# A change to a kernel

A Trainium2 kernel in raw Bass. Each change is traced through the code before it is run; then its result is given, and at the end why.

## The inputs

From the reference program:

~~~python
D_MODEL = 2048
BATCH = 1
SEQ = 256
DEPTH = 1
CTX_LEN = 256
GRID_W = 64
N_BRANCH = 4
BRANCH_W = D_MODEL // N_BRANCH
GROUP_W = 128
N_GROUPS = BRANCH_W // GROUP_W
N_IN_SLICES = 8
IN_W = N_IN_SLICES * BRANCH_W
POOL_WINDOWS = (2, 4, 8, 16)
CHUNK = 128
CONV_W = 4
LRU_C = 8.0
NA_HEADS = N_GROUPS
NA_HEAD_DIM = GROUP_W
NA_WIN_R = 8
NA_WIN_C = 16
D_FF = -(-(8 * D_MODEL) // (3 * 256)) * 256
EPS = 1e-6
NEG_INF = -1e30
kernel_name = "hybrid_pool_sgu_rglru_natten_gated_merge"
_drawn_inputs = setup_inputs
def setup_inputs(seed: int = 0) -> dict:
    key = jax.random.key(seed)
    ks = jax.random.split(key, 32)
    f32 = jnp.float32
    D = D_MODEL
    def nrm(k, shape, std):
        return jax.random.normal(k, shape, f32) * std
    a_c = jax.random.uniform(ks[21], (DEPTH, 2, BRANCH_W), f32, 0.9, 0.999)
    a_base = a_c ** (1.0 / LRU_C)
    return {
        "x": nrm(ks[0], (BATCH, SEQ, D), 1.0),
        "c": nrm(ks[1], (BATCH, D), 1.0),
        "ctx": nrm(ks[2], (BATCH, CTX_LEN, D), 1.0),
        "c_ctx": nrm(ks[3], (D,), 1.0),
        "w_mod": nrm(ks[4], (DEPTH, D, 6 * D), 0.5 * D ** -0.5),
        "b_mod": nrm(ks[5], (DEPTH, 6 * D), 0.02),
        "g_mix": 1.0 + nrm(ks[6], (DEPTH, D), 0.02),
        "g_ffn": 1.0 + nrm(ks[7], (DEPTH, D), 0.02),
        "g_final": 1.0 + nrm(ks[8], (D,), 0.02),
        "w_in": nrm(ks[9], (DEPTH, D, IN_W), D ** -0.5),
        "w_pool": nrm(ks[10], (DEPTH, N_GROUPS, GROUP_W, GROUP_W), GROUP_W ** -0.5),
        "pool_scale": 1.0 + nrm(ks[11], (DEPTH, BRANCH_W), 0.1),
        "gmlp_ln_g": 1.0 + nrm(ks[12], (DEPTH, BRANCH_W), 0.02),
        "w_sp": nrm(ks[13], (DEPTH, N_GROUPS, CHUNK, CHUNK), CHUNK ** -0.5),
        "b_sp": 1.0 + nrm(ks[14], (DEPTH, N_GROUPS, CHUNK), 0.1),
        "conv_w": nrm(ks[15], (DEPTH, CONV_W, BRANCH_W), CONV_W ** -0.5),
        "conv_b": nrm(ks[16], (DEPTH, BRANCH_W), 0.02),
        "w_rg": nrm(ks[17], (DEPTH, 2, N_GROUPS, GROUP_W, GROUP_W), GROUP_W ** -0.5),
        "b_rg": nrm(ks[18], (DEPTH, 2, BRANCH_W), 0.1),
        "w_ig": nrm(ks[19], (DEPTH, 2, N_GROUPS, GROUP_W, GROUP_W), GROUP_W ** -0.5),
        "b_ig": nrm(ks[20], (DEPTH, 2, BRANCH_W), 0.1),
        "lru_lam": jnp.log(a_base) - jnp.log1p(-a_base),
        "rpb": nrm(ks[22], (DEPTH, NA_HEADS, 2 * NA_WIN_R - 1, 2 * NA_WIN_C - 1), 0.1),
        "w_branch": nrm(ks[23], (DEPTH, N_BRANCH, BRANCH_W, D), BRANCH_W ** -0.5),
        "w_gate": nrm(ks[24], (DEPTH, D, N_BRANCH, D), D ** -0.5),
        "w_out": nrm(ks[25], (DEPTH, D, D), D ** -0.5),
        "w_ffn_gate": nrm(ks[26], (DEPTH, D, D_FF), D ** -0.5),
        "w_ffn_up": nrm(ks[27], (DEPTH, D, D_FF), D ** -0.5),
        "w_ffn_down": nrm(ks[28], (DEPTH, D_FF, D), D_FF ** -0.5),
    }
def setup_inputs(seed=0):
    import zlib
    import numpy as np
    out = dict(_drawn_inputs(seed))
    spreads = {}
    factors = {'g_mix': 5.79,
     'g_ffn': 33.597,
     'g_final': 23.021,
     'pool_scale': 14.576,
     'gmlp_ln_g': 67.16,
     'b_sp': 14.015,
     'b_rg': 23.971,
     'b_ig': 20.673,
     'rpb': 200.0,
     'conv_b': 10.387}
    for name, (base, spread) in spreads.items():
        noise = np.random.default_rng([zlib.crc32(name.encode()), seed]).standard_normal(out[name].shape)
        drawn = base * np.exp(spread * noise) if base else spread * noise
        out[name] = __import__('jax').numpy.asarray(drawn.astype(out[name].dtype))
    for name, factor in factors.items():
        out[name] = (out[name] * factor).astype(out[name].dtype)
    return out
~~~

## The kernel

This version passes the check below. Parts that the changes do not touch are left out, as marked.

~~~python
from contextlib import ExitStack
import numpy as np
import concourse.bass as bass
from concourse import mybir
F32 = mybir.dt.float32
F32R = mybir.dt.float32r
ALU = mybir.AluOpType
ACT = mybir.ActivationFunctionType
AX_X = mybir.AxisListType.X
P = 128
D = 2048
T = 256
KT = D // P
BW = 512
# ... lines 15 to 48 left out
FFN0 = OUT0 + 4 * 8
# ... lines 50 to 55 left out
PA_BMOD, PA_GMIX, PA_GFFN = 0, 96, 112
PB_PS, PB_CW, PB_CB, PB_BR, PB_BI, PB_LAM = 0, 4, 20, 24, 32, 40
# ... lines 58 to 71 left out
    def did(self, ins):
        ins.then_inc(self.sem, 1)
        self.n += 1
        return ins
    def wait(self, back=0):
        n = self.n - back
        self.eng.wait_ge(self.sem, n if self.i is None else n + self.i * self.per)
# ... lines 79 to 85 left out
def build(nc, x, c, ctx, c_ctx, w_mod, b_mod, g_mix, g_ffn, g_final, w_in, w_pool, pool_scale,
# ... lines 87 to 89 left out
    with ctxs:
# ... lines 91 to 109 left out
        CST = sb("CST", [P, CST_N])
        IDENT = CST[:, 0:P]
        PA = sb("PA", [P, P])
        PB = sb("PB", [P, PB_N])
        MC1 = sb("MC1", [P, 2 * KT, 2])
        A1 = sb("A1", [P, KT, 2])
        MC2 = sb("MC2", [P, 4 * KT])
        A2 = sb("A2", [P, KT])
        EPSC = sb("EPSC", [P, 1])
        ST = sb("ST", [P, 64])
# ... lines 120 to 122 left out
        ATT = sb("ATT", [P, 8704])
        XT = ATT[:, 0:8192].rearrange("p (s k t) -> p s k t", s=2, k=KT)
        PAROW = ATT[:, 8192:8320]
# ... lines 126 to 136 left out
        SG = ATT[:, 4096:5120]
        TG = ATT[:, 5120:6144]
        HD = ATT[:, 6144:7168]
        with nc.sbuf_tensor("BRR", [P, 12896], F32R) as BRR:
            pass
        BR = sb("BR", [P, 12896])
# ... lines 143 to 169 left out
        XM = BR[:, 0:4096].rearrange("p (s n) -> p s n", s=2)
        HF = BR[:, 4096:8192].rearrange("p (k t) -> p k t", k=KT)
# ... lines 172 to 177 left out
        DG = ATT[:, 7168:7424].rearrange("p (s n) -> p s n", s=2)
        GROW = (MR[:, 0, :], MR[:, 1, :], ACCM[:, 0, :], ACCM[:, 1, :])
        GROWS = (MR.rearrange("p s e -> p (s e)"), ACCM.rearrange("p s e -> p (s e)"))
        GFB = BR[:, 10368:12416]
        ONES = BRR[:, 10240:10240 + P]
# ... lines 183 to 192 stand in the diff
            slots = [RAWX[:, j, :] for j in range(3)] + [MR.rearrange("p s e -> p (s e)"), ACCM.rearrange("p s e -> p (s e)")]
            slots += [BR[:, j * PC:(j + 1) * PC] for j in range(4)]
            return slots[p % MOD_RING]
        def flat(ap):
            return ap.rearrange("p (b e) -> p b e", b=2)
# ... lines 198 to 204 left out
        S = {}
        def s(name):
            if name not in S:
                S[name] = sem(name)
            return S[name]
# ... lines 210 to 218 left out
        def _(sp):
# ... lines 220 to 238 left out
            tokens = (ctx[0, 0:P, :], ctx[0, P:T, :], x[0, 0:P, :], x[0, P:T, :])
            for k in range(4):
                sp.dma_start(XTOK[:, k, :], tokens[k]).then_inc(s(f"tokens{k}"), 16)
# ... lines 242 to 297 left out
        def _(pool):
            rows = [(PAROW, 0, b_mod[0].rearrange("(a n) -> a n", n=P)),
# ... lines 300 to 307 left out
]
# ... lines 309 to 321 left out
            for half in range(2):
                for h in range(NB):
                    src = bass.AP(toeplitz.tensor, (h * NDR + 1 - half) * GRID * PITCH + GRID - 1,
                                  [[PITCH - 1, GRID], [GRID * PITCH, 6], [1, GRID]])
                    pool.dma_start(TB[half * GRID:(half + 1) * GRID, h, :, :], src).then_inc(s("tb_in"), 16)
# ... lines 327 to 350 left out
            for t in range(2):
                pool.dma_start(XM[:, t, :], x[0, t * P:(t + 1) * P, :]).then_inc(s("x_again"), 16)
# ... lines 353 to 358 left out
            pool.wait_ge(s("xm_new"), 5)
            gate_bias(5 * D)
        @block.scalar
        def _(act):
# ... lines 363 to 455 left out
            def gate(f, n, b):
# ... lines 457 to 465 left out
                act.activation(flat(S4[:, n, :]), pair(b), ACT.Sigmoid).then_inc(s("gate_read"), 1)
            def straight(w):
# ... lines 468 to 473 left out
                if w == STARTED:
# ... lines 475 to 477 left out
                    act.activation(LRC[:, 1, :], LRC[:, 0, :], ACT.Exp, scale=-1.0).then_inc(s("explam"), 1)
# ... lines 479 to 482 left out
                if w == 55:
                    act.wait_ge(s("v_stats"), 1)
                    act.activation(ST[:, 32:34], ST[:, 28:32].rearrange("p (t e) -> p t e", e=2)[:, :, 1], ACT.Sqrt,
                                   bias=EPSC[:, 0:1]).then_inc(s("v_std"), 1)
                for half, w0 in enumerate((ATT_A, ATT_B)):
                    if w == w0 + 4:
                        for u in range(4):
                            act.wait_ge(s("row_max"), 4 * half + u + 1)
                            act.activation(PR[:, u, :], ps[:, 4 + u, :], ACT.Exp, bias=ST[:, 8 + u:9 + u],
                                           accum_out=ST[:, 12 + u:13 + u]).then_inc(s("exps"), 1)
                    if w == w0 + 11:
                        for u in range(4):
                            act.wait_ge(s("p_turned"), 4 * half + u + 1)
                            if half:
                                act.wait_ge(s("att_av"), 2)
                            act.activation(PT[:, u // 2, :, u % 2 * P:u % 2 * P + P],
                                           ps[:, 4 + u, :].rearrange("p (j t) -> p j t", j=4), ACT.Copy).then_inc(s("pt"), 1)
                    if w == w0 + 16:
                        for hh in range(2):
                            act.wait_ge(s("att_av"), 2 * half + hh + 1)
                            act.wait_ge(used, 8 * 3 + 8 + 4)
                            act.activation(Y[:, 12 + 2 * half + hh, 0, :], ps[:, 4 + 2 * hh, 0:T], ACT.Copy).then_inc(s("att_hi"), 1)
                if w == SMALL_MM + 4:
                    act.wait_ge(s("pool_mm"), 1)
                    for g in range(G4):
                        act.activation(Y[:, g, 0, :], ps[:, 4 + g // 2, g % 2 * T:g % 2 * T + T], ACT.Copy,
                                       scale=PB[:, PB_PS + g:PB_PS + g + 1]).then_inc(s("pool_hi"), 1)
                if w == SMALL_MM + 5:
                    act.wait_ge(s("sgu_float"), 1)
                    act.activation(Y[:, 4:8, 0, :], YF, ACT.Copy).then_inc(s("sgu_hi"), 1)
                if w in LRU_SPLIT_AT:
# ... lines 514 to 516 left out
                    act.activation(GATES_HI[:, g], GATES[:, g], ACT.Copy).then_inc(s("gates_hi"), 1)
                if w + 2 in LRU_AT:
# ... lines 519 to 524 left out
                    act.activation(ZH, Z[:, g % 2, :], ACT.Copy).then_inc(s("conv_hi"), 1)
                if w == 70:
                    act.wait_ge(s("gelu_arg"), 1)
                    act.activation(S4[:, 3, :], S4[:, 3, :], ACT.Sigmoid, scale=2.0 * (2.0 / np.pi) ** 0.5).then_inc(s("gelu_sig"), 1)
                for g in range(G4):
                    if w in (LRU_AT[g] + 5, LRU_AT[g] + 6):
                        for d in (w - LRU_AT[g] - 5,):
# ... lines 532 to 538 left out
                            act.activation(LT[:, d, 3, :], ps[:, 4 + 2 * d, :], ACT.Sigmoid, bias=PB[:, PB_BR + col:PB_BR + col + 1]).then_inc(s("lru_r"), 1)
                            act.activation(LT[:, d, 1, :], ps[:, 5 + 2 * d, :], ACT.Sigmoid, bias=PB[:, PB_BI + col:PB_BI + col + 1]).then_inc(s("lru_i"), 1)
                    if w in (LRU_AT[g] + 6, LRU_AT[g] + 7):
                        for d in (w - LRU_AT[g] - 6,):
# ... lines 543 to 545 left out
                            act.activation(LT[:, d, 2, :], LT[:, d, 3, :], ACT.Tanh, scale=LRC[:, 6, col:col + 1]).then_inc(s("lru_t"), 1)
                            act.activation(LT[:, d, 3, :], LT[:, d, 3, :], ACT.Exp, scale=LRC[:, 7, col:col + 1]).then_inc(s("lru_e"), 1)
                    if w in (LRU_AT[g] + 8, LRU_AT[g] + 9):
                        for d in (w - LRU_AT[g] - 8,):
                            act.wait_ge(s("lru_t"), 2 * g + d + 1)
                            act.activation(LT[:, d, 2, :], LT[:, d, 2, :], ACT.Sqrt).then_inc(s("lru_s"), 1)
                    if w == LRU_AT[g] + 13:
                        act.wait_ge(s("lru_float"), g + 1)
                        act.activation(Y[:, 8 + g, 0, :], HS, ACT.Copy).then_inc(s("lru_hi"), 1)
# ... lines 555 to 559 left out
            def merged(f):
                src = pair(6).rearrange("p b e -> p (b e)") if f == 3 else MG[:, f, :]
                return src.rearrange("p (k t) -> p k t", k=4)
            def merged_high(f):
# ... lines 564 to 568 left out
                act.activation(HX[:, 4 * f:4 * f + 4, 0, :], merged(f), ACT.Copy).then_inc(s("mg_hi"), 1)
            def mixed_block(f):
                for w in range(BLK):
# ... lines 572 to 575 left out
                    if w == MG_TURN_AT + 5:
                        act.wait_ge(s("mg_turned"), f)
                        act.activation(MG[:, bass.ds(f - 1, 1), :].rearrange("p o (b e) -> p (o b) e", b=2), pair(6), ACT.Copy)\
# ... lines 579 to 584 left out
            def square(n):
                act.wait_ge(s("xm_new"), n + 1)
                for t in range(2):
                    if n or t:
                        act.wait_ge(s("sq"), 2 * n + t)
                    act.activation(JUNK, XM[:, t, n * BW:(n + 1) * BW], ACT.Square,
                                   accum_out=ST[:, 16 + 4 * t + n:17 + 4 * t + n]).then_inc(s("sq"), 1)
            def sums_high(g, n, src, groups):
                act.wait_ge(s("mod_used"), groups * KT + 2)
# ... lines 594 to 599 stand in the diff
                    high((OUT0 + 8 * n) // 4, j)
                    if w < 3:
                        sums_high(0, w, ACCB[:, w, :], 11)
                    if w == 24:
                        sums_high(0, 3, ACCB[:, 0, :], 12)
                    if w == 5:
# ... lines 606 to 626 stand in the diff
                if w == 2:
                    act.wait_ge(s("gate1_spread"), 1)
                act.activation(AHEAD_HI[w], RAW[:, w, :], ACT.Copy).then_inc(hi_done, 1)
            def high_behind(w):
                act.wait_ge(landed[w % RING], FFN0 // 4 * 16 + 32)
                act.wait_ge(used, FFN0 + w - 3)
                act.activation(HI[:, w % RING, :], RAW[:, w % RING, :], ACT.Copy).then_inc(hi_done, 1)
            act.activation(ST[:, 62:63], EPSC[:, 0:1], ACT.Sqrt)
            for w in range(4):
                high_ahead(w)
# ... lines 637 to 656 stand in the diff
            h2_high(10)
            high(FFN0 // 4, 9)
            h2_high(11)
            high(FFN0 // 4, 10)
            high(FFN0 // 4, 11)
            def ffn_gate(m, last):
# ... lines 663 to 672 stand in the diff
            with act.Fori(1, FC - 1) as m:
                base = LOOP0 - 24 + m * 24
                for w in range(24):
# ... lines 676 to 690 left out
            for i in range(8):
                n, t = i // 2, i % 2
                at = 4 * t + n if n < 3 else 12 + t
                if i == 6:
                    act.activation(ST[:, 63:64], EPSC[:, 0:1], ACT.Sqrt)
                act.wait_ge(s("xf_new"), n + 1 if n < 3 else 4 + t)
                if i:
                    act.wait_ge(s("sqf"), i)
# ... lines 699 to 708 stand in the diff
        def _(dve):
            own = Own(dve, own_v)
            tt, ts, stt = dve.tensor_tensor, dve.tensor_scalar, dve.scalar_tensor_tensor
            def low(p, j):
                dve.wait_ge(hi_done, p + 1)
                tt(LO[:, j % RING, :], RAW[:, j % RING, :], HI[:, j % RING, :], ALU.subtract).then_inc(lo_done, 1)
# ... lines 715 to 726 left out
            own.did(dve.reduce_sum(PICK, IDENT.rearrange("p (g j) -> p j g", g=4)[:, 0:4, :], AX_X)); own.wait()
# ... lines 728 to 734 left out
            def mod1_columns(ch):
                dve.wait_ge(s("mod1_turned"), ch + 1)
                n, k = CW // P, ch * CW // P
                sums = ps[:, 7, 64 + 4 * k:64 + 4 * (k + n)].rearrange("p (k w) -> p k w", w=4)
                for part in range(2):
                    k0 = (1 - part) * KT + k
                    bias = PA[:, PA_BMOD + k0:PA_BMOD + k0 + n]
                    own.did(tt(MC1[:, k0:k0 + n, :], sums[:, :, 2 * part:2 * part + 2],
                               bias.unsqueeze(2).to_broadcast([P, n, 2]), ALU.add))
                own.wait()
                stt(A1[:, k:k + n, :], MC1[:, KT + k:KT + k + n, :], 1.0,
                    PA[:, PA_GMIX + k:PA_GMIX + k + n].unsqueeze(2).to_broadcast([P, n, 2]), ALU.add, ALU.mult)\
# ... lines 747 to 770 left out
            for k in range(4):
                dve.wait_ge(s("rms"), k + 1)
                own.did(dve.reciprocal(ST[:, 4 + k:5 + k], ST[:, 4 + k:5 + k])); own.wait()
                ts(XTOK[:, k, :], XTOK[:, k, :], ST[:, 4 + k:5 + k], None, ALU.mult).then_inc(s("rows_scaled"), 1)
# ... lines 775 to 814 left out
            def mod_columns(g, bank):
                dve.wait_ge(s("mod_turned"), g + 1)
                sums = MC2[:, bass.ds(g * 4, 4)]
                own.did(dve.reduce_sum(sums, ps[:, bank, :].rearrange("p (k n) -> p k n", k=4), AX_X))
                own.wait()
                tt(sums, sums, PA[:, bass.ds(g * 4 + 48, 4)], ALU.add).then_inc(s("mod_read"), 1)
            def straight(w):
# ... lines 822 to 827 left out
                if w == 27:
# ... lines 829 to 832 left out
                    tt(VAL[:, 2:4, :], pair(4), values[:, 2:4, :], ALU.add).then_inc(s("values_set"), 1)
# ... lines 834 to 840 left out
                if w == 36:
                    dve.wait_ge(s("explam"), 1)
                    own.did(ts(LRC[:, 2, :], LRC[:, 1, :], 2.0, None, ALU.add)); own.wait()
                    own.did(dve.reciprocal(LRC[:, 2, :], LRC[:, 2, :])); own.wait()
                    own.did(tt(LRC[:, 2, :], LRC[:, 2, :], LRC[:, 1, :], ALU.mult)); own.wait()
                    own.did(tt(LRC[:, 3, :], LRC[:, 2, :], LRC[:, 2, :], ALU.mult)); own.wait()
                    own.did(ts(LRC[:, 4, :], LRC[:, 3, :], 1.0 / 17, 1.0 / 15, ALU.mult, ALU.add)); own.wait()
                    for d in (13, 11, 9, 7, 5, 3, 1):
                        own.did(tt(LRC[:, 4, :], LRC[:, 4, :], LRC[:, 3, :], ALU.mult)); own.wait()
                        own.did(ts(LRC[:, 4, :], LRC[:, 4, :], 1.0 / d, None, ALU.add)); own.wait()
                    own.did(stt(LRC[:, 4, :], LRC[:, 4, :], 2.0, LRC[:, 2, :], ALU.mult, ALU.mult)); own.wait()
                    own.did(ts(LRC[:, 5, :], PB[:, PB_LAM:PB_LAM + 8], -1.0, 0.0, ALU.mult, ALU.max)); own.wait()
                    own.did(tt(LRC[:, 5, :], LRC[:, 5, :], LRC[:, 4, :], ALU.add)); own.wait()
                    own.did(ts(LRC[:, 6, :], LRC[:, 5, :], 4.0, None, ALU.mult))
                    own.did(ts(LRC[:, 7, :], LRC[:, 5, :], -8.0, None, ALU.mult))
                if w == 23:
                    dve.wait_ge(s("tb_in"), 16 * 8)
                    tt(TB.rearrange("p h j n -> p (h j) n"), TB.rearrange("p h j n -> p (h j) n"),
                       CST[:, CST_MASK:CST_MASK + GRID].unsqueeze(1).to_broadcast([P, 24, GRID]), ALU.add).then_inc(s("tb"), 1)
                for half, w0 in enumerate((ATT_A, ATT_B)):
                    if w == w0 + 4:
                        for u in range(4):
                            h, t = 2 * half + u // 2, u % 2
                            masked = ps[:, 4 + u, T:2 * T].rearrange("p (j n) -> p j n", j=4)
                            dve.wait_ge(s("scores"), 4 * half + u + 1)
                            own.did(tt(masked, masked, TB[:, h, 2 - 2 * t:6 - 2 * t, :], ALU.add)); own.wait()
                            dve.reduce_max(ST[:, 8 + u:9 + u], ps[:, 4 + u, :], AX_X, negate=True).then_inc(s("row_max"), 1)
                    if w == w0 + 6:
                        for u in range(4):
                            dve.wait_ge(s("exps"), 4 * half + u + 1)
                            own.did(dve.reciprocal(ST[:, 12 + u:13 + u], ST[:, 12 + u:13 + u]))
                        own.wait()
                        for u in range(4):
                            ts(PR[:, u, :], PR[:, u, :], ST[:, 12 + u:13 + u], None, ALU.mult).then_inc(s("probs"), 1)
# ... lines 875 to 896 left out
                if w in POOL_AT:
# ... lines 898 to 908 left out
                    own.did(tt(YF[:, g, :], cur[:, PAD:PAD + T], RC[:, g, :], ALU.mult)); own.wait()
                    if g == G4 - 1:
                        tt(YF, YF, ZP[:, :, PAD:PAD + T], ALU.subtract).then_inc(s("pooled"), 1)
                if w == 69:
# ... lines 913 to 916 left out
                    own.did(ts(g3, g3, 0.044715, 1.0, ALU.mult, ALU.add)); own.wait()
# ... lines 918 to 939 left out
                for g in range(G4):
# ... lines 941 to 947 left out
                    if w in (LRU_AT[g] + 9, LRU_AT[g] + 10):
                        for d in (w - LRU_AT[g] - 9,):
# ... lines 950 to 953 left out
                            own.did(stt(TH, EA, 1.0, TH, ALU.add, ALU.mult)); own.wait()
                            dve.wait_ge(s("lru_w"), n + 1)
                            own.did(tt(I, TH, I, ALU.mult))
                    if w in (LRU_AT[g] + 9, LRU_AT[g] + 11):
                        for d in ((w - LRU_AT[g] - 9) // 2,):
                            R, I, TH, EA = (LT[:, d, k, :] for k in range(4))
                            own.wait()
                            if d == 0:
                                dve.tensor_tensor_scan(R, EA, I, 0.0, ALU.mult, ALU.add).then_inc(s("lru_scan"), 1)
                            else:
# ... lines 964 to 966 left out
                                dve.tensor_tensor_scan(R[:, T:2 * T][:, ::-1], EA[:, T:2 * T][:, ::-1], I[:, T:2 * T][:, ::-1],
                                                       R[:, 0:1], ALU.mult, ALU.add).then_inc(s("lru_scan"), 1)
                    if w == LRU_AT[g] + 11:
# ... lines 970 to 972 left out
                        own.did(tt(HS, LT[:, 0, 0, T:2 * T], LT[:, 1, 0, T:2 * T], ALU.add)); own.wait()
                        tt(HS, HS, LG[:, g * T:g * T + T], ALU.mult).then_inc(s("lru_float"), 1)
# ... lines 975 to 1007 left out
            def merge(f, n, b):
# ... lines 1009 to 1011 left out
                if n == 0:
                    if not isinstance(f, int) or f:
                        dve.wait_ge(s("mg_turned"), f)
                    tt(m, pair(b), flat(S4[:, n, :]), ALU.mult).then_inc(s("merge_read"), 1)
                    dve.wait_ge(s("merge_read"), f * 4 + (n + 1))
                    dve.memset(ST[:, 54:55], 0.0).then_inc(s("merge_add"), 1)
                else:
                    tt(flat(S4[:, n, :]), pair(b), flat(S4[:, n, :]), ALU.mult).then_inc(s("merge_read"), 1)
                    dve.wait_ge(s("merge_read"), f * 4 + (n + 1))
                    dve.wait_ge(s("merge_add"), f * 4 + n)
                    tt(m, m, flat(S4[:, n, :]), ALU.add).then_inc(s("merge_add"), 1)
# ... lines 1023 to 1031 left out
            ts(ONES, IDENT, 0.0, 1.0, ALU.mult, ALU.add).then_inc(s("branches_made"), 1)
# ... lines 1033 to 1036 left out
            def mixed_block(f, turns):
                for w in range(BLK):
                    low(f * BLK + (MIX0 + w), w % 4)
# ... lines 1040 to 1058 left out
            def a2():
                dve.wait_ge(s("mod_read"), 8)
                stt(A2[:, :], MC2[:, KT:2 * KT], 1.0, PA[:, PA_GFFN:PA_GFFN + KT], ALU.add, ALU.mult).then_inc(s("a2"), 1)
# ... lines 1062 to 1065 left out
            def gate1_row(n):
# ... lines 1067 to 1069 left out
                own.did(tt(GROW[n], ps[:, 4 + n, :], GROW[n], ALU.add)); own.wait()
                dve.memset(ST[:, 50 + n:51 + n], 0.0).then_inc(s("gate1_rows"), 1)
            def residual(n):
                dve.wait_ge(s("gate1_rows"), n + 1)
                if n == 0:
                    dve.wait_ge(s("x_again"), 32)
                dve.wait_ge(used, OUT0 + 8 * n + 8 + 4)
# ... lines 1077 to 1082 stand in the diff
                    if n == 0 and j == 0:
                        merged_low(2)
                    if n == 0 and j < 2:
# ... lines 1086 to 1096 left out
                    if 8 * n + j == 29:
                        gate1_row(3)
                    if n and j == 3:
# ... lines 1100 to 1107 stand in the diff
                else:
                    dve.wait_ge(used, OUT0 + 32 + 4)
                dve.wait_ge(s("gate1_rows"), 4)
                own.did(tt(TMP[:, t, :], ps[:, 2 + t, :], GROW[3], ALU.mult))
            def last_added(t):
                own.wait()
                xm = XM[:, t, 3 * BW:4 * BW]
# ... lines 1115 to 1132 stand in the diff
                dve.wait_ge(hi_done, FFN0 + w + 1)
                if w >= 2:
                    dve.wait_ge(s("gate1_spread"), w - 1)
                tt(AHEAD_LO[w], RAW[:, w, :], AHEAD_HI[w], ALU.subtract).then_inc(lo_done, 1)
            low_ahead(0)
            low_ahead(1)
            last_scaled(0)
# ... lines 1140 to 1180 stand in the diff
            def ffn_gated(m):
                dve.wait_ge(s("ffn_sig"), m + 1)
                tt(flat(TG), pair(0), flat(SG), ALU.mult).then_inc(s("ffn_gate_read"), 1)
# ... lines 1184 to 1190 stand in the diff
                    .then_inc(s("hid_lo"), 1)
            def down(m, n, last):
                dve.wait_ge(used, last + 1 + 4)
                dve.wait_ge(s("down_read"), m * 4 + (n + 1))
                tt(flat(ACC[:, n, :]), pair(4 + 2 * (n % 2)), flat(ACC[:, n, :]), ALU.add).then_inc(s("down_read"), 1)
            for w in range(12, 16):
                low(FFN0 + w, w)
                if w == 12:
                    ffn_gated(0)
            def chunk(m, mod):
                base = LOOP0 - 24 + m * 24
                for w in range(24):
                    low(base + w, w)
# ... lines 1204 to 1218 left out
            def gate2_rows(half):
                dve.wait_ge(s("bias_in"), 64)
                dve.wait_ge(s("gate2_spread"), half + 1)
                own.did(tt(GROWS[half], pair(4 + 2 * half).rearrange("p b e -> p (b e)"), GROWS[half], ALU.add))
                own.wait()
                dve.memset(ST[:, 60 + half:61 + half], 0.0).then_inc(s("gate2_rows"), 1)
            def final_add(n):
                acc = ACC[:, n, :].rearrange("p (s e) -> p s e", s=2)
                xm = XM[:, :, n * BW:(n + 1) * BW]
                own.did(tt(acc, acc, GROW[n].unsqueeze(1).to_broadcast([P, 2, BW]), ALU.mult)); own.wait()
                own.did(tt(xm, xm, acc, ALU.add)); own.wait()
            def final_down(n):
                dve.wait_ge(used, PRE0 + 16 + 2 * ENDING.index((FC - 1, n)) + 2 + 4)
                xm = XM[:, :, n * BW:(n + 1) * BW]
                own.did(tt(TMP, pair(4 + 2 * (n % 2)), GROW[n].unsqueeze(1).to_broadcast([P, 2, BW]), ALU.mult)); own.wait()
                tt(xm, xm, TMP, ALU.add).then_inc(s("xf_new"), 1)
# ... lines 1235 to 1268 left out
            def last_rows(t):
# ... lines 1270 to 1273 left out
                xm = XM[:, t, 3 * BW:4 * BW]
                own.did(tt(TMP[:, t, :], ps[:, 6 + t, :], GROW[3], ALU.mult)); own.wait()
                tt(xm, xm, TMP[:, t, :], ALU.add).then_inc(s("xf_new"), 1)
                dve.wait_ge(s("xf_new"), 4 + t)
                tt(OTOK[:, 3, t, :], xm, GFB[:, 3 * BW:4 * BW], ALU.mult).then_inc(s("y_new"), 1)
                if t == 0:
# ... lines 1280 to 1289 stand in the diff
            for t in range(2):
                last_rows(t)
        @block.tensor
        def _(pe):
            mm = pe.matmul
            def turn(o, src, start=True):
                n = src.shape[0]
                return mm(o, src, IDENT[0:n, 0:n], start=start, stop=True, is_transpose=True, skip_group_check=True)
            def rows3(o, wh, wl, xh, xl, first, last):
                mm(o, wh, xh, start=first, stop=False, skip_group_check=True)
                mm(o, wh, xl, start=False, stop=False, skip_group_check=True)
                return mm(o, wl, xh, start=False, stop=last, skip_group_check=True)
            def ready(p):
                pe.wait_ge(lo_done, p + 1 + 4)
            def weights(j, t, f):
                a = slice(t * BW + f * P, t * BW + f * P + P)
# ... lines 1306 to 1314 left out
            def piece_rows(p, j, lhs, outs, k0, first, last):
                ready(p)
                for t in range(2):
                    wh, wl = HI[:, j % RING, t * BW:(t + 1) * BW], LO[:, j % RING, t * BW:(t + 1) * BW]
                    for q, o in enumerate(outs):
                        xh, xl = lhs(k0 + t, q)
                        mm(o, xh, wh, start=first and t == 0, stop=False, skip_group_check=True)
                        mm(o, xh, wl, start=False, stop=False, skip_group_check=True)
                        i = mm(o, xl, wh, start=False, stop=last and t == 1, skip_group_check=True)
                i.then_inc(used, 1)
            def halves(b):
                return lambda f: (ps[:, b + f // 2, f % 2 * T:f % 2 * T + T], f % 2 == 0)
# ... lines 1327 to 1336 left out
            turn(ps[:, 6, 0:2 * KT], CROW).then_inc(s("c_turned"), 1)
            for b in range(4):
                turn(ps[:, b, 0:P], IDENT).then_inc(used, 1)
            def params_turn():
# ... lines 1341 to 1343 left out
                turn(ps[:, 5, 0:PB_N], PBROW).then_inc(s("params_turned"), 1)
# ... lines 1345 to 1425 left out
            def straight(w):
# ... lines 1427 to 1437 left out
                for half, w0 in enumerate((ATT_A, ATT_B)):
# ... lines 1439 to 1449 left out
                    if w == w0 + 7:
                        for u in range(4):
                            pe.wait_ge(s("probs"), 4 * half + u + 1)
# ... lines 1453 to 1455 left out
                    if w == w0 + 12:
                        for hh in range(2):
                            h = 2 * half + hh
                            pe.wait_ge(s("pt"), 4 * half + 2 * hh + 2)
# ... lines 1460 to 1604 left out
            def spread(g, n):
                mm(ps[:, 4 + n, :], ONES, SUMS_HI[g][n], start=True, stop=False)
                return mm(ps[:, 4 + n, :], ONES, SUMS_LO[g][n], start=False, stop=True)
# ... lines 1608 to 1614 left out
            def row_pass(p, hi, lo, lhs, q, o, k0, first, last):
                ready(p)
                for t in range(2):
                    wh, wl = hi[:, t * BW:(t + 1) * BW], lo[:, t * BW:(t + 1) * BW]
                    xh, xl = lhs(k0 + t, q)
                    i = rows3(o, xh, xl, wh, wl, first and t == 0, last and t == 1)
# ... lines 1621 to 1643 stand in the diff
                else:
                    pe.wait_ge(s("xm_new"), n - 1)
                for j in range(8 if n < 3 else 4):
                    if n == 0 and j % 2 == 0:
                        pe.wait_ge(s("mg_lo"), j // 2 + 1)
                    piece_rows(OUT0 + 8 * n + j, j, tokens_of(HX), row_banks(2 * (n % 2)), 2 * j, j == 0, j == 7)
                    if 8 * n + j == 2:
                        pe.wait_ge(s("mg_set"), 4)
# ... lines 1652 to 1657 stand in the diff
                for j in range(4, 8):
# ... lines 1659 to 1677 stand in the diff
                if w == 8:
                    pe.wait_ge(s("xm_new"), 5)
                piece_rows(FFN0 + w, w, tokens_of(HX), row_banks(2 * (w // 8)), w % 8 * 2, w % 8 == 0, w % 8 == 7)
# ... lines 1681 to 1683 left out
            def hidden_turn(m):
                pe.wait_ge(s("hid_float"), m + 1)
                for k in range(4):
                    for t in range(2):
                        i = turn(ps[:, 2 + k // 2, k % 2 * T + t * P:k % 2 * T + t * P + P],
                                 HD[:, t * BW + k * P:t * BW + (k + 1) * P], start=k % 2 + t == 0)
# ... lines 1690 to 1711 left out
            for half in range(2):
                for n in (2 * half, 2 * half + 1):
# ... lines 1714 to 1775 left out
~~~

## The check

Each version is built for the chip and then run in the instruction-level simulator with its race detector on. The run must end, and the outputs must be finite and agree with the reference within bounds. A version can fail by a data race, a semaphore race, a deadlock, NaN or inf, wrong values, a read of memory that it has not written, or a refusal by the build. The simulator fills memory that was never written with NaN and refuses most reads of bytes that still belong to an earlier tile. The race detector takes semaphore waits and drains, with what follows from them, as order. Queue order serves between TensorE's matmuls and transposes, except in the row-tile case below; on another engine it does not order a compute instruction's write after an earlier compute instruction's read, whatever the distance. It also counts as data races, when nothing orders them, two engines on one PSUM bank and 32-partition quadrant, reads included; two matmuls from different row tiles of one tiling mode into one bank and quadrant; and two Pool instructions in which different Q7 cores both read or both write the same 16 partitions, the cores being counted from each operand's start partition. A wait on an engine's compute instruction covers its earlier compute instructions. Most reads of SBUF or PSUM bytes last written under another tensor's name are refused, padding included.

## Change 1, to the kernel above

~~~diff
--- before.py
+++ after.py
@@ -183,10 +183,10 @@
         OTOK = ATT[:, 0:4096].rearrange("p (n s e) -> p n s e", n=4, s=2)
         ps = ctxs.enter_context(nc.psum_tensor("ps", [P, 8, BW], F32))
         def h2_unit(u):
-            b, w = 4 + u // 2 % 2 * 2, P if u < 8 else T
-            a = u % 2 * w
-            q, tokens = (u % 4, slice(u // 4 * P, u // 4 * P + P)) if u < 8 else (u - 4, slice(0, T))
-            return q, tokens, ps[:, b, a:a + w], ps[:, b + 1, a:a + w]
+            if u < 8:
+                half = u // 4
+                return u % 4, HF[:, :, half * P:half * P + P], ps[:, 6 + half, 0:P], slice(half * P, half * P + P)
+            return u - 4, HF.rearrange("p k (s t) -> p k s t", s=2), ps[:, 6:8, 0:P], slice(0, T)
         def pair(b):
             return ps[:, b:b + 2, :]
         def mod_raw(p):
@@ -594,6 +594,13 @@
                 if g == 0 and n == 3:
                     act.wait_ge(s("gate1_spread"), 1)
                 act.activation(SUMS_HI[g][n], src, ACT.Copy).then_inc(s("sums_hi"), 1)
+            def scaled_rows(n):
+                act.wait_ge(s("a2"), 1)
+                act.wait_ge(s("xm_turned"), n + 1)
+                for i in range(4):
+                    k = 4 * n + i
+                    act.activation(HF[:, k, :], ps[:, 4 + i // 2, i % 2 * T:i % 2 * T + T], ACT.Copy, scale=A2[:, k:k + 1])\
+                        .then_inc(s("xm_scaled"), 1)
             for n in range(4):
                 for j in range(8):
                     w = 8 * n + j
@@ -606,21 +613,20 @@
                         merged_high(3)
                     if n and j == 6:
                         square(n - 1)
+                    if w in (15, 23):
+                        scaled_rows(w // 8 - 1)
             def square_last(t):
                 act.wait_ge(s("xm_new"), 4 + t)
                 act.wait_ge(s("sq"), 6 + t)
                 act.activation(JUNK, XM[:, t, 3 * BW:4 * BW], ACT.Square, accum_out=ST[:, 19 + 4 * t:20 + 4 * t]).then_inc(s("sq"), 1)
             def root(t):
-                act.wait_ge(s("sum_2"), t + 1)
+                act.wait_ge(s("sums"), t + 1)
                 act.activation(ST[:, 24 + t:25 + t], ST[:, 24 + t:25 + t], ACT.Sqrt, bias=EPSC[:, 0:1], scale=1.0 / D)\
-                    .then_inc(s("rms2"), 1)
+                    .then_inc(s("rms"), 1)
             def h2_high(u):
-                q, tokens, even, _ = h2_unit(u)
-                act.wait_ge(s("h2_turned"), u // 2 + 1)
+                q, _, _, tokens = h2_unit(u)
                 k = 2 * q
-                act.activation(HF[:, k, tokens], even, ACT.Identity, scale=A2[:, k:k + 1], bias=MC2[:, k:k + 1]).then_inc(s("h2_even"), 1)
-                act.wait_ge(s("h2_even"), u + 1)
-                act.wait_ge(s("h2_odd"), u + 1)
+                act.wait_ge(s("h2_made"), 2 * u + 2)
                 act.activation(HX[:, k:k + 2, 0, tokens], HF[:, k:k + 2, tokens], ACT.Copy).then_inc(s("h2_hi"), 1)
             def high_ahead(w):
                 act.wait_ge(landed[w], FFN0 // 4 * 16 + 16)
@@ -637,20 +643,21 @@
             square_last(0)
             root(0)
             high_behind(4)
-            act.wait_ge(s("a2"), 1)
+            scaled_rows(2)
             h2_high(0)
             h2_high(1)
-            h2_high(2)
             square_last(1)
             root(1)
+            h2_high(2)
+            high_behind(5)
             h2_high(3)
-            high_behind(5)
             h2_high(4)
+            high_behind(6)
             h2_high(5)
-            high_behind(6)
             h2_high(6)
+            high_behind(7)
+            scaled_rows(3)
             h2_high(7)
-            high_behind(7)
             h2_high(8)
             h2_high(9)
             high(FFN0 // 4, 8)
@@ -663,10 +670,13 @@
                 act.wait_ge(used, last + 1 + 4)
                 if not (isinstance(m, int) and m == 0):
                     act.wait_ge(s("ffn_gate_read"), m)
-                act.activation(flat(SG), pair(0), ACT.Sigmoid).then_inc(s("ffn_sig"), 1)
+                for t in range(2):
+                    i = act.activation(SG[:, t * BW:(t + 1) * BW], ps[:, t, :], ACT.Sigmoid, scale=ST[:, 26 + t:27 + t])
+                i.then_inc(s("ffn_sig"), 1)
             def hidden_high(m, hid=HID):
                 act.wait_ge(s("hid_turned"), m + 1)
                 act.activation(hid[:, :, 0, :], pair(2).rearrange("p b (k t) -> p (b k) t", k=2), ACT.Copy).then_inc(s("hid_hi"), 1)
+            act.wait_ge(s("rstd"), 2)
             ffn_gate(0, FFN0 + 7)
             for w in range(12, 16):
                 high(FFN0 // 4, w)
@@ -699,10 +709,10 @@
                 act.activation(JUNK, XM[:, t, n * BW:(n + 1) * BW], ACT.Square, scale=float(D) ** -0.5,
                                accum_out=ST[:, at:at + 1]).then_inc(s("sqf"), 1)
                 if n == 3:
-                    act.wait_ge(s("sum_f"), 2)
+                    act.wait_ge(s("sums"), 4)
                     act.wait_ge(s("sqf"), 7 + t)
-                    act.activation(ST[:, 10 + t:11 + t], ST[:, at:at + 1], ACT.Sqrt, bias=ST[:, 8 + t:9 + t]).then_inc(s("rms3"), 1)
-                    act.wait_ge(s("rstd3"), t + 1)
+                    act.activation(ST[:, 10 + t:11 + t], ST[:, at:at + 1], ACT.Sqrt, bias=ST[:, 8 + t:9 + t]).then_inc(s("rms"), 1)
+                    act.wait_ge(s("rstd"), 2 + t + 1)
                     act.wait_ge(s("y_new"), 1)
                     act.activation(OTOK[:, 0, t, :], OTOK[:, 0, t, :], ACT.Copy, scale=ST[:, 10 + t:11 + t]).then_inc(s("rows_act"), 1)
         @block.vector
@@ -1077,6 +1087,7 @@
                 own.did(tt(TMP, pair(2 * (n % 2)), GROW[n].unsqueeze(1).to_broadcast([P, 2, BW]), ALU.mult)); own.wait()
                 xm = XM[:, :, n * BW:(n + 1) * BW]
                 tt(xm, xm, TMP, ALU.add).then_inc(s("xm_new"), 1)
+            a2()
             for n in range(4):
                 for j in range(8):
                     low(OUT0 + 8 * n + j, j)
@@ -1100,8 +1111,6 @@
                         residual(n - 1)
                     if n == 2 and j >= 4:
                         dve.memset(ACC[:, j - 4, :], 0.0).then_inc(s("down_read"), 1)
-            a2()
-            dve.wait_ge(s("a2"), 1)
             def last_scaled(t):
                 if t == 0:
                     dve.wait_ge(s("half_done"), 1)
@@ -1115,18 +1124,21 @@
                 tt(xm, xm, TMP[:, t, :], ALU.add).then_inc(s("xm_new"), 1)
             def squares_summed(t):
                 dve.wait_ge(s("sq"), 7 + t)
-                dve.reduce_sum(ST[:, 24 + t:25 + t], ST[:, 16 + 4 * t:20 + 4 * t], AX_X).then_inc(s("sum_2"), 1)
-            def rstd_diagonal(t):
-                dve.wait_ge(s("rms2"), t + 1)
-                own.did(dve.reciprocal(ST[:, 24 + t:25 + t], ST[:, 24 + t:25 + t])); own.wait()
-                ts(DG[:, t, :], IDENT, ST[:, 24 + t:25 + t], None, ALU.mult).then_inc(s("rstd_diag"), 1)
-            def h2_odd(u):
-                q, tokens, _, odd = h2_unit(u)
-                dve.wait_ge(s("h2_turned"), u // 2 + 1)
-                k = 2 * q + 1
-                ts(HF[:, k, tokens], odd, A2[:, k:k + 1], MC2[:, k:k + 1], ALU.mult, ALU.add).then_inc(s("h2_odd"), 1)
+                dve.reduce_sum(ST[:, 24 + t:25 + t], ST[:, 16 + 4 * t:20 + 4 * t], AX_X).then_inc(s("sums"), 1)
+            def rms_rows(t):
+                dve.wait_ge(s("rms"), t + 1)
+                ts(DG[:, t, :], IDENT, 0.0, ST[:, 24 + t:25 + t], ALU.mult, ALU.add).then_inc(s("rms_rows"), 1)
+            def rstd(t):
+                own.did(dve.reciprocal(ST[:, 26 + t:27 + t], ST[:, 24 + t:25 + t])); own.wait()
+                ts(ST[:, 28 + t:29 + t], ST[:, 26 + t:27 + t], ST[:, 26 + t:27 + t], None, ALU.mult).then_inc(s("rstd"), 1)
+            def h2_made(u):
+                q, rows, rms, _ = h2_unit(u)
+                dve.wait_ge(s("rms_spread"), 1 if u < 4 else 2)
+                dve.wait_ge(s("xm_scaled"), 4 * (q // 2) + 4)
+                for k in (2 * q, 2 * q + 1):
+                    stt(rows[:, k], rms, MC2[:, k:k + 1], rows[:, k], ALU.mult, ALU.add).then_inc(s("h2_made"), 1)
             def h2_low(u):
-                q, tokens, _, _ = h2_unit(u)
+                q, _, _, tokens = h2_unit(u)
                 split_low("h2_hi", u + 1, HX[:, 2 * q:2 * q + 2, 1, tokens], HF[:, 2 * q:2 * q + 2, tokens],
                           HX[:, 2 * q:2 * q + 2, 0, tokens], "h2_lo")
             def low_ahead(w):
@@ -1140,41 +1152,43 @@
             last_added(0)
             low_ahead(2)
             squares_summed(0)
-            rstd_diagonal(0)
+            rms_rows(0)
             low_ahead(3)
-            h2_odd(0)
-            h2_odd(1)
+            h2_made(0)
+            h2_made(1)
             h2_low(0)
             last_scaled(1)
             h2_low(1)
             last_added(1)
-            h2_odd(2)
-            h2_odd(3)
+            h2_made(2)
+            squares_summed(1)
             h2_low(2)
-            squares_summed(1)
-            rstd_diagonal(1)
+            h2_made(3)
+            rms_rows(1)
             h2_low(3)
             low(FFN0 + 4, 4)
-            h2_odd(4)
+            h2_made(4)
+            rstd(0)
             h2_low(4)
-            h2_odd(5)
+            h2_made(5)
+            rstd(1)
             h2_low(5)
+            h2_made(6)
             low(FFN0 + 5, 5)
-            h2_odd(6)
             h2_low(6)
-            h2_odd(7)
+            h2_made(7)
+            low(FFN0 + 6, 6)
             h2_low(7)
-            low(FFN0 + 6, 6)
+            h2_made(8)
             low(FFN0 + 7, 7)
-            h2_odd(8)
             h2_low(8)
-            h2_odd(9)
+            h2_made(9)
             h2_low(9)
             low(FFN0 + 8, 8)
-            h2_odd(10)
+            h2_made(10)
             h2_low(10)
             low(FFN0 + 9, 9)
-            h2_odd(11)
+            h2_made(11)
             h2_low(11)
             low(FFN0 + 10, 10)
             low(FFN0 + 11, 11)
@@ -1184,7 +1198,10 @@
             def hidden(m, last):
                 dve.wait_ge(used, last + 1 + 4)
                 dve.wait_ge(s("ffn_gate_read"), m + 1)
-                tt(flat(HD), pair(2), flat(TG), ALU.mult).then_inc(s("hid_float"), 1)
+                for t in range(2):
+                    i = stt(HD[:, t * BW:(t + 1) * BW], ps[:, 2 + t, :], ST[:, 28 + t:29 + t], TG[:, t * BW:(t + 1) * BW],
+                            ALU.mult, ALU.mult)
+                i.then_inc(s("hid_float"), 1)
             def hidden_low(m, hid=HID):
                 dve.wait_ge(s("hid_hi"), m + 1)
                 tt(hid[:, :, 1, :], pair(2).rearrange("p b (k t) -> p (b k) t", k=2), hid[:, :, 0, :], ALU.subtract)\
@@ -1280,10 +1297,10 @@
                     dve.wait_ge(s("sqf"), 6)
                     own.wait()
                     for u in range(2):
-                        dve.reduce_sum(ST[:, 8 + u:9 + u], ST[:, 4 * u:4 * u + 4], AX_X).then_inc(s("sum_f"), 1)
-                dve.wait_ge(s("rms3"), t + 1)
-                dve.reciprocal(ST[:, 10 + t:11 + t], ST[:, 10 + t:11 + t]).then_inc(s("rstd3"), 1)
-                dve.wait_ge(s("rstd3"), t + 1)
+                        dve.reduce_sum(ST[:, 8 + u:9 + u], ST[:, 4 * u:4 * u + 4], AX_X).then_inc(s("sums"), 1)
+                dve.wait_ge(s("rms"), 2 + t + 1)
+                dve.reciprocal(ST[:, 10 + t:11 + t], ST[:, 10 + t:11 + t]).then_inc(s("rstd"), 1)
+                dve.wait_ge(s("rstd"), 2 + t + 1)
                 dve.wait_ge(s("y_new"), 4 + t)
                 for n in (1, 2, 3):
                     ts(OTOK[:, n, t, :], OTOK[:, n, t, :], ST[:, 10 + t:11 + t], None, ALU.mult).then_inc(s("rows_dve"), 1)
@@ -1621,23 +1638,23 @@
                 if q:
                     i.then_inc(used, 1)
                 return i
-            def h2_turn(group):
-                if group < 4:
-                    pe.wait_ge(s("rstd_diag"), group // 2 + 1)
-                if group < 2:
-                    pe.wait_ge(s("gate1_rows"), 4)
+            def xm_turn(n):
+                pe.wait_ge(s("xm_new"), n + 1 if n < 3 else 5)
+                if n:
+                    pe.wait_ge(s("xm_scaled"), 4 * n)
                 else:
-                    pe.wait_ge(s("h2_lo"), 2 * group - 2)
-                pairs = (group % 2 * 2, group % 2 * 2 + 1) if group < 4 else (2 * group - 4, 2 * group - 3)
-                for odd in range(2):
-                    at = 0
-                    for q in pairs:
-                        for half in (group // 2,) if group < 4 else range(2):
-                            a = (2 * q + odd) * P
-                            i = mm(ps[:, 4 + group % 2 * 2 + odd, at:at + P], XM[:, half, a:a + P], DG[:, half, :],
-                                   start=at == 0, stop=True, skip_group_check=True)
-                            at += P
-                i.then_inc(s("h2_turned"), 1)
+                    pe.wait_ge(s("gate1_rows"), 3)
+                for i in range(4):
+                    a = (4 * n + i) * P
+                    for half in range(2):
+                        at = i % 2 * T + half * P
+                        d = turn(ps[:, 4 + i // 2, at:at + P], XM[:, half, a:a + P], start=at == 0)
+                d.then_inc(s("xm_turned"), 1)
+            def rms_spread(half):
+                pe.wait_ge(s("rms_rows"), half + 1)
+                pe.wait_ge(s("gate1_rows"), 4)
+                mm(ps[:, 6 + half, 0:P], DG[:, half, :], IDENT, start=True, stop=True, skip_group_check=True)\
+                    .then_inc(s("rms_spread"), 1)
             for n in range(4):
                 if n < 2:
                     pe.wait_ge(s("merge_read"), 15 + n)
@@ -1652,6 +1669,8 @@
                         merged_turn(3)
                     if 8 * n + j == 6:
                         gate1_spread(0, 3)
+                    if 8 * n + j in (13, 21):
+                        xm_turn(n - 1)
                     if 8 * n + j == 26:
                         gate1_spread(3, 1)
             for q in range(2):
@@ -1659,19 +1678,19 @@
                     i = row_pass(OUT0 + 24 + j, HI[:, j % RING, :], LO[:, j % RING, :], tokens_of(HX), q, ps[:, 2 + q, :],
                                  2 * j, False, j == 7)
                     if q and j == 6:
-                        h2_turn(0)
+                        rms_spread(0)
+                    if q == 0 and j == 4:
+                        xm_turn(2)
                 if q == 0:
                     i.then_inc(s("half_done"), 1)
-            h2_turn(1)
             for q in range(2):
                 for w in range(4):
                     pe.wait_ge(s("h2_lo"), 4 * q + w + 1)
                     row_pass(FFN0 + w, AHEAD_HI[w], AHEAD_LO[w], tokens_of(HX), q, ps[:, q, :], 2 * w, w == 0, False)
-                    if q == 0 and w >= 2:
-                        h2_turn(w)
-                    if q and w == 1:
-                        h2_turn(4)
-            h2_turn(5)
+                    if q == 0 and w == 2:
+                        rms_spread(1)
+                    if q == 0 and w == 3:
+                        xm_turn(3)
             for w in range(4, 16):
                 if w < 8:
                     pe.wait_ge(s("h2_lo"), w + 5)
~~~

### Trace

1. Hunks in order.
- `h2_unit`: now returns q, HF rows, an rms view in bank 6 or 7, and a token slice.
- ACT `scaled_rows(n)`: waits `a2` and `xm_turned`, reads banks 4 and 5, writes HF columns 4n..4n+3, increments `xm_scaled`. Called at w = 15 and 23 and twice later.
- `root`: waits `sums` (was `sum_2`), increments `rms` (was `rms2`).
- `h2_high`: waits `h2_made`.
- ACT order of the tail is changed.
- `ffn_gate`: two sigmoids scaled by ST 26/27, and a wait on `rstd` 2.
- ACT final rows: `sum_f`, `rms3`, `rstd3` become `sums` 4, `rms`, `rstd` 3 and 4.
- DVE: `a2()` moves ahead of the output loop.
- DVE `rms_rows`, `rstd`, `h2_made` replace `rstd_diagonal` and `h2_odd`.
- DVE order is changed.
- `hidden`: two `stt` with ST 28/29.
- DVE final rows: the same renaming.
- PE: `xm_turn` and `rms_spread` replace `h2_turn`, with new call places.

2. `h2_unit` by hand. u = 0 gives q 0, HF[:, :, 0:128], bank 6, slice 0:128. u = 4 gives q 0, HF[:, :, 128:256], bank 7. u = 8 gives q 4, HF as [P,16,2,128], banks 6 and 7 as [P,2,128]. In `h2_made`, `rows[:, k]` is [P,128] or [P,2,128], matching `rms`. The `stt` takes one PSUM tensor, one SBUF tensor and a [P,1] scalar, which DVE allows. Shapes agree.

3. Does the algebra hold? `rms_rows` makes DG[p, :] = rms[p]. `mm(..., DG, IDENT)` gives out[m, n] = DG[n, m] = rms[n], so the rms is spread over partitions. HF = A2·xm + MC2·rms, which is h2·rms. The gate is then sigmoid(rstd·z), and ST 28 holds rstd². TG = z·sig, HD = up·rstd²·TG, so both factors are restored. Arithmetically sound.

4. PSUM banks 4 and 5. Does `xm_turn(0)` overwrite a live gate1 row? The PE places it after piece 13 and waits `gate1_rows` 3, by which time DVE has read banks 4, 5 and 6. Row 3 lies in bank 7 (`ps[:, 4 + n, :]`). `xm_turn(n)` for n > 0 waits `xm_scaled` 4n, so ACT has finished its reads. `rms_spread` waits `gate1_rows` 4 before touching banks 6 and 7. Within a bank `start=at == 0` marks the first turn only; transposes do not need accumulation. No conflict appears here.

5. Deadlock in the new order? `xm_turn(0)` waits `xm_new` 1, from `residual(0)` at DVE n = 1, j = 3 (w = 11), before w = 13. `xm_turn(1)` at w = 21 waits `xm_new` 2 from w = 19, and `xm_scaled` 4 from ACT at w = 15. `xm_turn(2)` after q = 0, j = 4 waits `xm_new` 3 from w = 27, and 8 from ACT at w = 23. The last, `xm_turn(3)`, waits `xm_new` 5 and `xm_scaled` 12; ACT's `scaled_rows(2)` follows `high_behind(4)`, which needs `used` of an earlier piece. `rms_spread(1)` sits after row_pass w = 2, needing `h2_lo` 3, and DVE issues `rms_rows(1)` before `h2_low(3)`. ACT's `scaled_rows(3)` precedes `h2_high(7)`; the PE reaches `xm_turn(3)` with `h2_lo` 4. No cycle found.

6. `h2_made` counts: two per unit, and `h2_high(u)` waits 2u+2. u = 0 needs `xm_scaled` 4, u = 3 (q 3) needs 8, u = 8 (q 4) needs 12, u = 11 (q 7) needs 16. These match four increments per `scaled_rows`. `a2` is waited by ACT inside `scaled_rows`.

7. `a2()` moved: it waits `mod_read` 8. Groups 0..7 at four columns each fill MC2 0..31, as `mod_columns` shows, so A2's operands are complete. Where the increments come from is in omitted lines. HF's other users in BR 4096:8192 while w = 15 runs are also omitted; that is left open.

8. The renamed semaphores. Is `rms` a fresh name? `def s(name)` stores one semaphore per name in `S` and returns the same object thereafter. The kernel already has, in the token phase on DVE:
`for k in range(4): dve.wait_ge(s("rms"), k + 1)`.
That code is outside the diff and still stands. Passing k = 3 requires `rms` to have reached 4 before DVE proceeds to the mixing and output stages. Earlier the later stage had its own names, `rms2` and `rms3`, each counting from 0.

9. Now the new wait with numbers. `rms_rows(0)` does `dve.wait_ge(s("rms"), t + 1)`, so it waits for 1. The semaphore is at least 4 from the token phase, and no clear is printed. The wait passes at once. `rms_rows(1)` waits for 2, likewise already met. The intended values would have been 5 and 6. The offset 2 in `2 + t + 1` for the final rows shows that only `root`'s two increments were counted.

10. What follows. DVE order is `squares_summed(0)`, then `rms_rows(0)`. The first writes ST 24 by `reduce_sum` and increments `sums`. ACT's `root(0)` waits for `sums` and rewrites ST 24 in place with Sqrt, incrementing `rms` to 5. Nothing holds `rms_rows(0)` until then: it reads ST 24 as its scalar while ACT may be writing it. No other wait orders them before `rms_rows(0)`: `root`'s increment would tell DVE of the write, and the threshold 1 does not require it. The read is also unordered after DVE's own `reduce_sum`, whose increment goes to `sums`, which DVE does not wait on. The VectorE page of the Trainium skill says a `[P,1]` statistic used as the next op's scalar is read stale without a semaphore. So two unordered pairs on ST 24 exist, whatever the timing.

11. Could another wait between them rescue the order? `low_ahead(3)` and `h2_made` come after `rms_rows(0)`. For t = 1, `squares_summed(1)` and `rms_rows(1)` are separated by `h2_low(2)` and `h2_made(3)`, but `h2_low(2)` waits `h2_hi` 3, and ACT issues `h2_high(2)` after `root(1)`; that may order t = 1. It does nothing for t = 0.

12. The final rows: `rms` at least 3+t is already met too, so `dve.reciprocal(ST[:, 10 + t...])` is unordered with ACT's Sqrt into the same column. Same fault, later. Whether `sums` or `rstd` are also used in omitted early code is not shown.

13. Is this a semaphore race instead? The wait value 1 is met by one early increment, long ordered, so the wait itself is well defined; it merely orders nothing that is needed. Values would also be wrong, since a sum of squares may stand in place of its root, but the unordered accesses are met first, at `rms_rows(0)`.

14. Forecast: the rest of the rewrite looks consistent, but reusing the name `rms`, already at 4, leaves DVE's read of ST 24 unordered with ACT's write on every schedule. A data race is expected. The remaining doubt is an unseen reset of that semaphore.

Verdict before the run: it fails with a data race (chance of passing: 5 in 100).

### Result

The version failed with a data race.

~~~text
RaceCondition: Single-core race (core 0)
READ(ST) without proper synchronization with prior op WRITE(ST) which is DVE instruction #803, but this READ is only synchronized with DVE instructions through #801.
Prior Instruction I-5120 : DVE TensorReduce wait:S[sq]>=7 out=[dt.float32@ST_set+24:[[64, 128], [1, 1]]] in=[dt.float32@ST_set+16:[[64, 128], [1, 4]]] op=AluOpType.add axis=AxisListType.X  update:S[sums]++1
Current Instruction I-5122 : DVE TensorScalarPtr wait:S[rms]>=1 out=[dt.float32@ATT_set+7168:[[8704, 128], [1, 128]]] in=[dt.float32@CST_set:[[192, 128], [1, 128]], 0, dt.float32@ST_set+24:[[64, 128], [1, 1]]] op0=AluOpType.mult reverse0=False op1=AluOpType.add reverse1=False apply_transpose=False is_tensor_scalar_addr=False is_scalar_tensor_tensor=False is_tensor_tensor_scan=False negate_second_output=False  update:S[rms_rows]++1
~~~

## Trying a fix

Steps 8 to 10 found it: `S[rms]>=1` on I-5122 is met by token counts, leaving its ST+24 read behind #801, before TensorReduce #803. Stage-private semaphores are needed; `rms2`, `sum_2` and `rstd3` replace `rms`, `sums` and `rstd`, final rows included, the latter two likely shared.

~~~diff
--- before.py
+++ after.py
@@ -621,7 +621,7 @@
                 act.activation(JUNK, XM[:, t, 3 * BW:4 * BW], ACT.Square, accum_out=ST[:, 19 + 4 * t:20 + 4 * t]).then_inc(s("sq"), 1)
             def root(t):
-                act.wait_ge(s("sums"), t + 1)
+                act.wait_ge(s("sum_2"), t + 1)
                 act.activation(ST[:, 24 + t:25 + t], ST[:, 24 + t:25 + t], ACT.Sqrt, bias=EPSC[:, 0:1], scale=1.0 / D)\
-                    .then_inc(s("rms"), 1)
+                    .then_inc(s("rms2"), 1)
             def h2_high(u):
                 q, _, _, tokens = h2_unit(u)
@@ -677,5 +677,5 @@
                 act.wait_ge(s("hid_turned"), m + 1)
                 act.activation(hid[:, :, 0, :], pair(2).rearrange("p b (k t) -> p (b k) t", k=2), ACT.Copy).then_inc(s("hid_hi"), 1)
-            act.wait_ge(s("rstd"), 2)
+            act.wait_ge(s("rstd3"), 2)
             ffn_gate(0, FFN0 + 7)
             for w in range(12, 16):
@@ -710,8 +710,8 @@
                                accum_out=ST[:, at:at + 1]).then_inc(s("sqf"), 1)
                 if n == 3:
-                    act.wait_ge(s("sums"), 4)
+                    act.wait_ge(s("sum_2"), 4)
                     act.wait_ge(s("sqf"), 7 + t)
-                    act.activation(ST[:, 10 + t:11 + t], ST[:, at:at + 1], ACT.Sqrt, bias=ST[:, 8 + t:9 + t]).then_inc(s("rms"), 1)
-                    act.wait_ge(s("rstd"), 2 + t + 1)
+                    act.activation(ST[:, 10 + t:11 + t], ST[:, at:at + 1], ACT.Sqrt, bias=ST[:, 8 + t:9 + t]).then_inc(s("rms2"), 1)
+                    act.wait_ge(s("rstd3"), 2 + t + 1)
                     act.wait_ge(s("y_new"), 1)
                     act.activation(OTOK[:, 0, t, :], OTOK[:, 0, t, :], ACT.Copy, scale=ST[:, 10 + t:11 + t]).then_inc(s("rows_act"), 1)
@@ -1125,11 +1125,11 @@
             def squares_summed(t):
                 dve.wait_ge(s("sq"), 7 + t)
-                dve.reduce_sum(ST[:, 24 + t:25 + t], ST[:, 16 + 4 * t:20 + 4 * t], AX_X).then_inc(s("sums"), 1)
+                dve.reduce_sum(ST[:, 24 + t:25 + t], ST[:, 16 + 4 * t:20 + 4 * t], AX_X).then_inc(s("sum_2"), 1)
             def rms_rows(t):
-                dve.wait_ge(s("rms"), t + 1)
+                dve.wait_ge(s("rms2"), t + 1)
                 ts(DG[:, t, :], IDENT, 0.0, ST[:, 24 + t:25 + t], ALU.mult, ALU.add).then_inc(s("rms_rows"), 1)
             def rstd(t):
                 own.did(dve.reciprocal(ST[:, 26 + t:27 + t], ST[:, 24 + t:25 + t])); own.wait()
-                ts(ST[:, 28 + t:29 + t], ST[:, 26 + t:27 + t], ST[:, 26 + t:27 + t], None, ALU.mult).then_inc(s("rstd"), 1)
+                ts(ST[:, 28 + t:29 + t], ST[:, 26 + t:27 + t], ST[:, 26 + t:27 + t], None, ALU.mult).then_inc(s("rstd3"), 1)
             def h2_made(u):
                 q, rows, rms, _ = h2_unit(u)
@@ -1298,8 +1298,8 @@
                     own.wait()
                     for u in range(2):
-                        dve.reduce_sum(ST[:, 8 + u:9 + u], ST[:, 4 * u:4 * u + 4], AX_X).then_inc(s("sums"), 1)
-                dve.wait_ge(s("rms"), 2 + t + 1)
-                dve.reciprocal(ST[:, 10 + t:11 + t], ST[:, 10 + t:11 + t]).then_inc(s("rstd"), 1)
-                dve.wait_ge(s("rstd"), 2 + t + 1)
+                        dve.reduce_sum(ST[:, 8 + u:9 + u], ST[:, 4 * u:4 * u + 4], AX_X).then_inc(s("sum_2"), 1)
+                dve.wait_ge(s("rms2"), 2 + t + 1)
+                dve.reciprocal(ST[:, 10 + t:11 + t], ST[:, 10 + t:11 + t]).then_inc(s("rstd3"), 1)
+                dve.wait_ge(s("rstd3"), 2 + t + 1)
                 dve.wait_ge(s("y_new"), 4 + t)
                 for n in (1, 2, 3):
~~~

With `rms2` starting at zero, `rms_rows(0)` waits for the Sqrt of `root(0)`, which itself waits for the reduction. The final rows follow two increments of each name, so their offsets stay right. Three names serve both stages, and the change freed more names than it and this patch add, so the semaphore total should not grow. The remaining risk is a later fault hidden by this one, such as an ST column shared with left-out lines. Chance of passing: 82 in 100.

The patched version passed the check.

The pass confirms that separate `rms2` counts cure the fault in the simulator; the patched version was not run on a chip. The patch gives up only the name sharing, and the rest of the rewrite stands. That `sums` and `rstd` were shared earlier was a guess at left-out lines: no run tested those two renames alone, so their need is not proven. The final-row `rms2` hunks were not run alone either, but the printed code shows their need: `rms` at 3 and 4 is met by the four token counts. The try's sentence that stage-private semaphores are needed is too strict: with only the printed uses of `rms`, thresholds of 5 and 6 there, and of 7 and 8 in the final rows, would give the same order. That variant was not run.

## Why change 1 failed

A wait for at least a count orders only the increments needed to reach it. Before the change `rms2` counted from 0 in this stage, so 1 meant that `root(0)` had finished, and with it the sum that `root(0)` waits for.

The rule is the race detector's; the VectorE page of the Trainium skill supports only that the read of the `[P,1]` sum as a scalar needs an order after the `reduce_sum`. A chip would be harmed: a stale value or the unrooted sum could reach `DG`. Not run.

The trace in hindsight. Steps 8 to 10 decided it, and step 10 named the reported pair.

Step 11 left t = 1 at "may order": `h2_low(2)` waits `h2_hi` 3, and ACT issues `h2_high(2)` after `root(1)`, so the read in `rms_rows(1)` does follow that Sqrt.

The patched version settles the doubts of steps 5 and 7 about deadlock and the early HF writes, for the simulator. The final-row fault of step 12 is gone there too, by `rms2`. Its question about `sums` and `rstd` stays open, since the patch renamed both.

To carry over. When a change renames semaphores to a shared name, search the whole kernel for earlier increments of that name and add them to each new wait's threshold; a wait that those earlier increments already meet orders none of the new ones.
